# A change to a kernel

A Trainium2 kernel in raw Bass for eight cores. Each change is traced through the code before it is run; then its result is given, and at the end why.

## The inputs

From the reference program:

~~~python
D_MODEL = 2048
BATCH = 4
SEQ = 2048
DEPTH = 1
GRID_W = 64
CTX_LEN = 256
HEAD_DIM = 128
N_Q_HEADS = 12
N_KV_HEADS = 4
Q_PER_KV = N_Q_HEADS // N_KV_HEADS
N_FOURIER_GROUPS = 4
FOURIER_GROUP_DIM = 128
ATTN_WIDTH = N_Q_HEADS * HEAD_DIM
KV_WIDTH = N_KV_HEADS * HEAD_DIM
FOURIER_WIDTH = N_FOURIER_GROUPS * FOURIER_GROUP_DIM
IN_WIDTH = ATTN_WIDTH + 2 * KV_WIDTH + FOURIER_WIDTH
MIX_WIDTH = ATTN_WIDTH + FOURIER_WIDTH
D_FF = 4 * D_MODEL
Q_BLOCK = 128
ROPE_THETA = 10000.0
ROPE_AXIS_DIM = HEAD_DIM // 2
N_MOD = 6
EPS = 1e-6
kernel_name = "hybrid_gqa_fourier_dit_prefix_layer"
def setup_inputs(seed: int = 0) -> dict:
    key = jax.random.key(seed)
    ks = jax.random.split(key, 16)
    f32 = jnp.float32
    n = lambda k, shape, s: jax.random.normal(k, shape, f32) * s
    return {
        "x": n(ks[0], (BATCH, SEQ, D_MODEL), 1.0),
        "c": n(ks[1], (BATCH, D_MODEL), 1.0),
        "ctx": n(ks[2], (BATCH, CTX_LEN, D_MODEL), 1.0),
        "c_ctx": n(ks[3], (D_MODEL,), 1.0),
        "w_ada": n(ks[4], (DEPTH, D_MODEL, N_MOD * D_MODEL), D_MODEL ** -0.5),
        "b_ada": n(ks[5], (DEPTH, N_MOD * D_MODEL), 0.02),
        "norm1_g": 1.0 + n(ks[6], (DEPTH, D_MODEL), 0.02),
        "w_in": n(ks[7], (DEPTH, D_MODEL, IN_WIDTH), D_MODEL ** -0.5),
        "q_norm_g": 1.0 + n(ks[8], (DEPTH, HEAD_DIM), 0.02),
        "k_norm_g": 1.0 + n(ks[9], (DEPTH, HEAD_DIM), 0.02),
        "w_fourier": n(ks[10], (DEPTH, N_FOURIER_GROUPS, FOURIER_GROUP_DIM, FOURIER_GROUP_DIM), FOURIER_GROUP_DIM ** -0.5),
        "w_out": n(ks[11], (DEPTH, MIX_WIDTH, D_MODEL), MIX_WIDTH ** -0.5),
        "norm2_g": 1.0 + n(ks[12], (DEPTH, D_MODEL), 0.02),
        "w_mlp1": n(ks[13], (DEPTH, D_MODEL, D_FF), D_MODEL ** -0.5),
        "w_mlp2": n(ks[14], (DEPTH, D_FF, D_MODEL), D_FF ** -0.5),
        "final_norm_g": 1.0 + n(ks[15], (D_MODEL,), 0.02),
    }
~~~

## The kernel

This version passes the check below. Parts that the changes do not touch are left out, as marked.

~~~python
import heapq
from itertools import chain
import numpy as np
from contextlib import ExitStack
import concourse.bass as bass
import concourse.mybir as mybir
from concourse.bass_utils import run_bass_kernel_spmd
F32 = mybir.dt.float32
BF16 = mybir.dt.bfloat16
ALU = mybir.AluOpType
AF = mybir.ActivationFunctionType
AX = mybir.AxisListType
D = 2048
# ... lines 14 to 18 left out
EPS = 1e-6
# ... lines 20 to 22 left out
TAIL = {'pe': 0.164, 'act': 0.12, 'dve': 0.09, 'pool': 0.15, 'sp': 0.0}
# ... lines 24 to 27 left out
class Rec:
    def __init__(self, nc):
        self.nc = nc
        self.ops = []
        self.base = {}
        self.dma_cnt = {}
        self.level = 0.0
        self.lag = 0
    def buf(self, name, off, shape, dt=F32):
# ... lines 37 to 66 left out
    def add(self, eng, fn, reads=(), writes=(), dur=0.1, dma=None, nbytes=0, level=None, after=(), far=((), ())):
# ... lines 68 to 75 left out
        self.ops.append(dict(i=i, eng=eng, fn=fn, r=r, w=w, dur=dur, dma=dma, nbytes=nbytes, ev=ev, after=after,
                             prio=(self.level if level is None else level, i + self.lag)))
# ... lines 78 to 84 left out
    def mms(self, items, level=None, more=False):
        dur = 0.0
        for o, l, r, a, b in items:
            n = self.fs(r)
            c = max(n / 2.4 + 1.5, 26) / 1e3
            if r.dtype == F32:
                c *= 4
            if l.shape[1] == 32:
                c /= 4
            dur += c
        if items[0][1].shape[1] == 32:
            dur += 0.2
        def fn(e):
            for o, l, r, a, b in items:
                ins = e.matmul(o, lhsT=l, rhs=r, start=a, stop=b, skip_group_check=more)
            return ins
        self.add('pe', fn, [x for it in items for x in (it[1], it[2])], [it[0] for it in items], dur, level=level)
    def acc(self, out, pairs, step=4, level=None):
        n = len(pairs)
        for k in range(0, n, step):
            self.mms([(out, l, r, q == 0, q == n - 1) for q, (l, r) in list(enumerate(pairs))[k:k + step]], level)
    def trs(self, items, ident, level=None):
# ... lines 107 to 111 left out
    def act(self, out, in_, func, scale=1.0, bias=None, accum=None, level=None):
        kw = {}
        reads, writes = [in_], [out]
        dur = 0.051 + self.fs(in_) / 1.2e3
        if not isinstance(scale, float):
            reads.append(scale)
            dur += 0.108
        if bias is not None:
            kw['bias'] = bias
            if not isinstance(bias, float):
                reads.append(bias)
        if accum is not None:
            kw['accum_out'] = accum
            writes.append(accum)
            dur += 0.19
        self.add('act', lambda e: e.activation(out=out, in_=in_, func=func, scale=scale, **kw), reads, writes, dur, level=level)
    def tt(self, out, a, b, op, eng='dve', level=None):
        n = self.fs(out)
        if eng == 'dve':
            half = not self.inps(a, b) and all(x.dtype == BF16 for x in (out, a, b))
            dur = (n / (2 if half else 1) + 80 + 58 * self.inps(a, b)) / 960.
        else:
            dur = 0.25 + n * 1.85e-3
        self.add(eng, lambda e: e.tensor_tensor(out=out, in0=a, in1=b, op=op), [a, b], [out], dur, level=level)
    def stt(self, out, a, s, b, op0, op1, level=None):
        self.add('dve', lambda e: e.scalar_tensor_tensor(out=out, in0=a, scalar=s, in1=b, op0=op0, op1=op1),
                 [a, b] + ([] if isinstance(s, float) else [s]), [out], (self.fs(out) + 64 + 58 * self.inps(a, b)) / 960., level=level)
    def ts(self, out, a, s1, s2, op0, op1=None, level=None):
        kw = {} if op1 is None else dict(op1=op1)
        self.add('dve', lambda e: e.tensor_scalar(out=out, in0=a, scalar1=s1, scalar2=s2, op0=op0, **kw),
                 [a] + [s for s in (s1, s2) if s is not None and not isinstance(s, float)], [out],
                 (self.fs(out) / (1 if self.inps(a) else 2) + 64) / 960., level=level)
    def copy(self, out, in_, eng='dve', level=None):
        if eng == 'act':
            self.add('act', lambda e: e.copy(out=out, in_=in_), [in_], [out], 0.051 + self.fs(in_) / 1.2e3, level=level)
        else:
            self.add('dve', lambda e: e.tensor_copy(out=out, in_=in_), [in_], [out], (self.fs(out) + 50) / 960., level=level)
    def inps(self, *aps):
        return any(self.base[a.tensor.name][0] == 'P' for a in aps)
    def memset(self, out, v, eng='dve', level=None):
        self.add(eng, lambda e: e.memset(out, v), [], [out], 0.1, level=level)
    def dma(self, q, out, in_, key, load=True, level=None, after=(), far=((), ())):
        nb = 4 * 128 * (self.fs(out) if load else self.fs(in_))
        return self.add(q, lambda e: e.dma_start(out=out, in_=in_), [] if load else [in_], [out] if load else [],
                        0.55 if q == 'pool' else 0.45, dma=key, nbytes=nb, level=level, after=after, far=far)
    def graph(self):
# ... lines 158 to 162 left out
        index = {s: {c: k for k, c in enumerate(sorted(cuts[s]))} for s in cuts}
        lastw = {s: [None] * len(index[s]) for s in cuts}
        rd = {s: [[] for _ in index[s]] for s in cuts}
        for op in self.ops:
            i, eng, deps = op['i'], op['eng'], {}
# ... lines 168 to 219 left out
        for _ in range(PASSES):
# ... lines 221 to 230 left out
    def list_schedule(self, took):
# ... lines 232 to 251 left out
        while len(order) < len(ops):
# ... lines 253 to 263 left out
            while pend[e] and pend[e][0][0] <= t:
                _, p, i = heapq.heappop(pend[e])
# ... lines 266 to 270 left out
            done = free[e] + TAIL[e]
            if op['dma'] is not None:
                issued[e].append((free[e], i))
                done = free[e] + took[i]
            op['t1'] = done
            order.append(op)
            for q in succ[i]:
                if i not in ops[q]['pre']:
                    est[q] = max(est[q], free[e])
                else:
                    same = ops[q]['eng'] == e and op['dma'] is None
                    to = ops[q]['eng']
# ... lines 283 to 287 left out
    def plan(self):
# ... lines 289 to 296 left out
        for op in self.order:
            eng = op['eng']
# ... lines 299 to 328 left out
    def emit(self, stack):
# ... lines 330 to 334 left out
        dsem = {k: stack.enter_context(nc.semaphore('d_' + str(k))) for k in self.dma_cnt}
        per = {e: [o for o in self.order if o['eng'] == e] for e in ENGS}
        def run(name, eng):
            for op in per[name]:
                for kind, a, b, q in op['waits']:
                    if kind == 1:
                        eng.wait_ge(esem[a], self.sig[q])
                    else:
                        eng.wait_ge(dsem[a], b)
                ins = op['fn'](eng)
                if op['dma'] is not None:
                    ins.then_inc(dsem[op['dma']], 16)
                elif op['i'] in self.sig:
                    ins.then_inc(esem[name], 1)
            if name == 'sp':
                for k, v in self.dma_cnt.items():
                    if k.startswith('out'):
                        eng.wait_ge(dsem[k], v)
        with nc.Block() as block:
            @block.tensor
            def _(e):
                run('pe', e)
            @block.scalar
            def _(e):
                run('act', e)
            @block.vector
            def _(e):
                run('dve', e)
            @block.gpsimd
            def _(e):
                run('pool', e)
            @block.sync
            def _(e):
                run('sp', e)
ORDER = [8, 14, 10, 12, 9, 15, 11, 13, 0, 6, 2, 4, 1, 7, 3, 5, 16, 17]
KSEQ = [4, 5, 8, 7, 9, 6, 10, 0, 11, 1, 12, 2, 13, 3, 14, 15, 16, 17]
KORDER = [ORDER[n] for n in KSEQ if n < 16]
NPAIR = 32
GROUPS = [10, 9, 9, 4]
KH = max(GROUPS)
QUADS = (3, 0, 1, 2)
DORDER = [(0, 1, 2, 3, 4, 5, 6, 7), (7, 6, 1, 0, 3, 2, 5, 4), (0, 1, 2, 3, 4, 5, 6, 7)]
# ... lines 377 to 382 stand in the diff
        [(12, 4, 'pool', 2), (0, 4, 'dve', 4), (4, 4, 'dve', 4), (8, 4, 'dve', 4)],
        [(12, 4, 'pool', 2), (0, 4, 'dve', 4), (4, 4, 'dve', 4), (8, 4, 'dve', 4)]]
CB = {}
CF = {}
def _slots():
    o = 0
    for n, w in (('ident', 128), ('ones', 128), ('selb', 384), ('dft2', 16), ('rr2', 8)):
        CB[n] = (o, w)
        o += w
    CB['_'] = (o, 0)
# ... lines 393 to 396 left out
    CF['_'] = (o, 0)
_slots()
def build_program():
    nc = bass.Bass("TRN2", target_bir_lowering=False)
    R = Rec(nc)
    def din(name, shape, dt=F32):
        return nc.dram_tensor(name, list(shape), dt, kind="ExternalInput").ap()
    xt_d = din("xt", [18 * 128, 2048])
    xo_d = din("xo", [2 * 128, 16 * 512])
    wada_d = din("w_ada", [48 * 128, 16 * 256])
# ... lines 407 to 413 stand in the diff
    wf_d = din("w_f", [128, 512])
    cb_d = din("cb", [128, CB['_'][0]])
    cf_d = din("cf", [128, CF['_'][0]])
    ropek_d = din("rope_k", [8 * 128, 256])
    ropeq_d = din("rope_q", [128, 1024])
    ct_d = din("dft_c", [128, 4 * 512])
    st_d = din("dft_s", [128, 4 * 512])
    idf_d = din("ident", [128, 128])
    rr_d = din("dft_r", [1, 4 * 512])
    ccsc_d = din("dft_ch", [128, 256])
    mid_d = nc.dram_tensor("mid", [32 * 128, 512], F32, kind="Internal").ap()
    out_d = nc.dram_tensor("out", [2 * 16 * 128, 512], F32, kind="ExternalOutput").ap()
    with ExitStack() as st:
        slab_bytes = 207 * KB + 768
        st.enter_context(nc.sbuf_tensor("slab", [128, slab_bytes // 4], F32))
        R.sb0 = nc.sbuf_base - slab_bytes
        psum = [st.enter_context(nc.psum_tensor("ps_%d" % b, [128, 512], F32)) for b in range(8)]
        PS = [p[:, :] for p in psum]
        for b in range(8):
            R.base[PS[b].tensor.name] = ('P', b * 2048)
        PSB = [p[:, :].bitcast(BF16) for p in psum]
        o = [0]
        def small(name, shape, dt=F32):
            n = int(np.prod(shape)) * (2 if dt == BF16 else 4)
            b = R.buf(name, o[0], shape, dt)
            o[0] += -(-n // 32) * 32
            return b
        cb = small('cb', [CB['_'][0]], BF16)
        cf = small('cf', [CF['_'][0]])
        modcol = small('modcol', [6, 16, 2])
        gs = small('gs', [16, 2])
        gs2 = small('gs2', [16])
        stat = small('stat', [18, 6])
        qst = small('qst', [16, 12])
        rcol = small('rcol', [4, 2])
        buc = small('buc', [4])
# ... lines 450 to 455 stand in the diff
        SQA = small('sqa', [512])
        o_sqa = o[0] - 2 * KB
        assert o[0] <= 11.5 * KB, o[0]
        def cbv(n):
            return cb[:, CB[n][0]:CB[n][0] + CB[n][1]]
        def cfv(n):
            return cf[:, CF[n][0]:CF[n][0] + CF[n][1]]
        ident, ones = cbv('ident'), cbv('ones')
        dft2, rr2 = cbv('dft2'), cbv('rr2')
# ... lines 465 to 467 left out
        def at(name, kb, shape, dt=F32):
            return R.buf(name, int((kb - 0.5 if kb < 144 else kb) * KB), shape, dt)
        H = [at('h_%d' % i, 12 + 4 * i, [16, 128], BF16) for i in range(8)]
        WU = at('wu', 60, [16, 512], BF16)
        WV = at('wv', 76, [16, 512], BF16)
        WK = at('wk', 92, [16, 512], BF16)
# ... lines 474 to 476 left out
        HF = [at('hf_%d' % i, 52 + 4 * i, [16, 128], BF16) for i in range(2)]
        qT = [at('qT_%d' % i, kb, [4, 1024], BF16) for i, kb in enumerate((76, 92, 100))]
        mixF = at('mixF', 84, [4, 1024], BF16)
# ... lines 480 to 484 left out
        XS = [at('xs_%d' % i, kb, [16, 128]) for i, kb in enumerate((144, 152, 160, 192, 176, 184))]
        XI = [4, 1, 5, 2, 0, 3, 0, 1, 2, 3, 0, 1, 2, 3, 0, 1, 1, 0]
        SQ = [at('sqx_%d' % i, kb, [16, 128], BF16) for i, kb in enumerate((168, 200))]
        Y = [at('y_%d' % i, 176 + 2 * i, [512]) for i in range(4)]
        YL = Y + [at('yl_%d' % i, kb, [512]) for i, kb in enumerate((186, 190, 172, 174))]
        YK = [at('yk_%d' % i, kb, [512]) for i, kb in enumerate((168, 170, 174))]
# ... lines 491 to 495 left out
        BK, BKC, BVD = [at(n, 194 + 2 * i, [512]) for i, n in enumerate(('bk', 'bkc', 'bvd'))]
        BQ = [R.buf('bq_0', o_sqa, [512]), at('bq_1', 196, [512])]
        ROP = [at('rope_%d' % i, 200 + i, [2, 128]) for i in range(2)]
        RQ = [at('ropeq_%d' % i, 198 + 6 * i, [4, 128]) for i in range(2)]
        ROG = [at('ropeg_%d' % i, 202 + i, [256]) for i in range(2)]
        UA = at('ua', 204, [512])
        CT = at('dftc', 144, [4, 512], BF16)
        ST = at('dfts', 148, [4, 512], BF16)
        AB = [at('ab_%d' % i, 156 + i, [512], BF16) for i in range(4)]
        WCS = at('wcs', 204, [3, 4, 128], BF16)
        RR = at('rr', 152, [4, 512], BF16)
        WFT = at('wft', 156, [512])
# ... lines 508 to 514 stand in the diff
        H21 = [at('h2_1', 140, [4, 512], BF16), at('h2_2', 192, [12, 512], BF16)]
        SQN = [at('sqn_%d' % i, 204 + i, [512], BF16) for i in range(2)]
        SQB = at('sqb', 206, [512], BF16)
        TMP = [BV, cf[:, CF['qg'][0]:CF['qg'][0] + 512]]
        HSA = at('hs_a', 144, [8, 512], BF16)
        HS1 = at('hs_1', 152, [8, 512], BF16)
        HS2 = at('hs_2', 176, [8, 512], BF16)
        WC = [at('wc_%d' % i, 60 + 8 * i, [4, 8, 128], BF16) for i in range(2)]
        WRAW = [at('wr_%d' % i, 12 + 5 * i, [2, KH, 128], BF16) for i in range(4)]
        WSUM = [at('ws_%d' % i, 32 + 2.5 * i, [KH, 128], BF16) for i in range(4)]
        A2 = [at('a2_%d' % i, kb, [KH, 512], BF16) for i, kb in enumerate((76, 86, 96, 42, 108, 118, 128))]
        AL = at('al', 52, [8, 512], BF16)
        PL = [A2[c][:, KH - 1, :] for c in range(7)] + [AL[:, i, :] for i in range(8)] + [at('al_1', 188, [512], BF16)]
        PLS = [PL[7:11], PL[11:15], PL[0:4], PL[4:7] + PL[15:16]]
        TT = ([at('tt_%d' % i, kb, [512]) for i, kb in enumerate((106, 184, 186, 204))] + TMP + [SQA])
        W2L = [at('wl_%d' % i, kb, [n, 8, 128], BF16) for i, (kb, n) in enumerate(((140, 2), (200, 2), (138, 1), (12, 5), (108, 2), (76, 4)))]
        AR = [at('ar_%d' % i, (60 + 2 * i) if i < 8 else (36 + 2 * i), [512]) for i in range(12)]
        AF_ = {k: at('accf_%d' % i, kb, [4, 512]) for i, (k, kb) in enumerate((((0, 0), 60), ((1, 0), 68), ((0, 2), 144), ((1, 2), 152),
                                                                            ((0, 1), 160), ((0, 3), 168), ((1, 1), 176), ((1, 3), 192)))}
        TN = [at('tn_%d' % i, 96 + 2 * i, [512]) for i in range(2)]
        def ACCF(tg, d):
            return AF_[tg, d // 4][:, d % 4, :]
        def ACC(tg, d):
            return A1[:, d, :] if tg else A0[d // 8][:, d % 8, :]
        def H2(tg, k):
            if tg == 0:
                return H20[:, k, :]
            return H21[0][:, k, :] if k < 4 else H21[1][:, k - 4, :]
        def rows(t, i, n=128):
            return t[i * n:(i + 1) * n, :]
        cnt = {}
        def rot(name, n):
            cnt[name] = cnt.get(name, -1) + 1
            return cnt[name] % n
        R.level = 0
# ... lines 550 to 556 left out
        def ada(i, slots, key, dlevel, level, banks, after=(), parts=1):
# ... lines 558 to 580 left out
        def bias_rows(w, bank, level, br=BR):
# ... lines 582 to 586 left out
        def bias_bc(sel, bank, dst, br=BR):
# ... lines 588 to 593 left out
        def load_win(cbk, dst, key, level, after=()):
# ... lines 595 to 601 left out
        last = []
        for i in range(8):
            last = ada(8 + i, AD0, 'ada', 0.0, 0.0, [7, 6], last)
            if i % 2 == 0:
                last = load_quarter(WV, wv_d, i // 2, 'wv', 0.0, last)
        def evac(out, in_, which, n=2):
# ... lines 608 to 623 left out
        def qk(bank, y, rstd, bias, rope, g2, dst, late=False, slot=None, on_act=False):
# ... lines 625 to 656 left out
        def uprime(n):
            t = ORDER[n]
            R.level = 0.95
            s3, ha, hb, x, hf = stat[:, n, :], hs[n - 1], hs[n], XS[XI[n]], HF[n // 2 % 2]
# ... lines 661 to 680 left out
        NLATE = 8
        def vu(n):
# ... lines 683 to 688 left out
            sq = SQ[n % 2 if n < NLATE else 0]
# ... lines 690 to 692 left out
            s3 = stat[:, n, :]
# ... lines 694 to 736 left out
        last = load_win(3, WK, 'wk', 0.1, last)
        links = {n: keys[n]() for n in range(NF)}
        for q in range(4):
            last = load_quarter(WU, wu_d, q, 'wu', 0.1, last)
# ... lines 741 to 748 left out
        for i in range(8):
            last = ada(i, AD0[0:2], 'adz', 0.2, 0.5, [7, 6], last, 2)
# ... lines 751 to 764 left out
        R.level = 1.6
# ... lines 766 to 818 left out
        def q_block(cbk, pbanks, tbanks, tiles=range(8)):
            w = WQ[cbk % 2]
            bq = BQ[cbk % 2]
            if cbk:
                bias_rows(w, tbanks[rot('tq', len(tbanks))], R.level)
                bias_bc(selb[0], tbanks[rot('tq', len(tbanks))], bq)
            for t in tiles:
                h, rstd = hslot[t]
                b = pbanks[rot('pq', len(pbanks))]
                R.acc(PS[b], [(h[:, k, :], w[:, k, :]) for k in range(16)])
                yield qk(b, Y[rot('yd', 4)], rstd, bq, RQ[t // 4][:, t % 4, :], qg2, qT[cbk][:, :, t * 128:(t + 1) * 128])
        def load_rq(i):
            R.dma('sp', RQ[i].rearrange("p k n -> p (k n)"), ropeq_d[:, 512 * i:512 * (i + 1)], 'ropeq%d' % i)
        load_rq(0)
        load_rq(1)
        R.level = 1.8
        done = None
        for out in q_block(0, [0, 1, 2], [6, 7], range(4)):
            if done:
                done(6 + rot('tq', 2))
            done = out
        done(6 + rot('tq', 2))
        load_wq(1, 1.85)
        def side():
            q = chain(q_block(0, [6, 7], [7, 6], range(4, 8)), q_block(1, [6, 7], [7, 6]), q_block(2, [6, 7], [7, 6]))
            na, nq, done = 23, 0, None
            for u in range(24):
                while nq < 20 and nq < 2 + u:
                    if done:
                        done(6 + rot('tq', 2))
                    done = next(q)
                    nq += 1
                    if nq == 4:
                        load_wq(2, 1.95)
                if nq == 20 and done:
# ... lines 854 to 872 stand in the diff
            kv = hd // 3
            q = qT[hd // 4][:, hd % 4, qg * 512:(qg + 1) * 512]
            ob = [3 + rot('ob', 3) for _ in range(2)]
            for ci, ch in enumerate(ORDER):
                sb = rot('sb', 3)
                pt = PT[rot('pt', 7)]
                if ci in (4, 13):
# ... lines 880 to 885 stand in the diff
                R.lag = 0
                for f in range(2):
                    R.mms([(PS[ob[f]][:, i * 129:(i + 1) * 129], pt[:, (2 * f + i) * 128:(2 * f + i + 1) * 128], V[:, ci, kv, 0:129],
                            ci == 0 and i == 0, ci == 17 and i == 1) for i in range(2)])
            ot = OT[u % 2]
            for f in range(2):
                o3 = PS[ob[f]][:, 0:258].rearrange("p (i d) -> p i d", i=2)
                rc = rcol[:, rot('rc', 4), :]
                R.add('dve', lambda e, o_=rc.unsqueeze(2), i_=o3[:, :, 128:129]: e.reciprocal(out=o_, in_=i_), [o3], [rc], 0.1)
                for i in range(2):
                    R.stt(ot[:, 2 * f + i, :], o3[:, i, 0:128], rc[:, i:i + 1], BV[:, kv * 128:(kv + 1) * 128], ALU.mult, ALU.add)
            def out(ot=ot, q=q):
                b = 6 + rot('tq', 2)
                R.trs([(PSB[b][:, i * 128:(i + 1) * 128], ot[:, i, :]) for i in range(4)], ident)
# ... lines 900 to 990 stand in the diff
                self.P, self.Q, self.R = [PS[3 * (n % 2) + i] for i in range(3)]
                self.rhs = dict(m5=b22, m2=b11, m3=b3, m4=b4, m1=b1, m6=b6, m7=b7)
                wa, wb = WRAW[2 * (n % 2)], WRAW[2 * (n % 2) + 1]
                half = lambda w, i: w.rearrange("p a k n -> p (a k n)")[:, i * kh * 128:(i + 1) * kh * 128]
                self.a22, self.a11, self.a12, self.a21 = half(wa, 0), half(wa, 1), half(wb, 0), half(wb, 1)
                self.w = wa, wb
            def load(self, i):
                n = 2 * self.kh * 128
                return R.dma('pool', self.w[i].rearrange("p a k n -> p (a k n)")[:, 0:n], self.src[:, n * i:n * i + n], 'wr%d' % (2 * (self.n % 2) + i))
            def sums(self):
                n = self.kh * 128
                self.s1, self.s5, self.s2 = [flat(WSUM[rot('ws', 4)])[:, 0:n] for _ in range(3)]
                R.tt(self.s1, self.a11, self.a22, ALU.add)
                R.tt(self.s5, self.a11, self.a12, ALU.add)
                R.tt(self.s2, self.a21, self.a22, ALU.add)
                R.tt(self.a12, self.a22, self.a12, ALU.subtract)
                R.tt(self.a21, self.a11, self.a21, ALU.subtract)
            def product(self, bank, w, m, start, stop):
                r = self.rhs[m]
                for k in range(0, self.kh, 4):
                    R.mms([(bank, w[:, i * 128:(i + 1) * 128], r[i], start and i == 0, stop and i == self.kh - 1)
                           for i in range(k, min(k + 4, self.kh))], more=not start)
            def first(self):
                self.s, self.r = temp(), temp()
                self.product(self.P, self.a22, 'm4', True, True)
                R.copy(self.s, self.P, 'act')
            def second(self):
                self.product(self.Q, self.a11, 'm3', True, True)
                R.tt(self.s, self.s, self.Q, ALU.add)
            def mid(self):
                self.product(self.R, self.s1, 'm1', True, True)
                self.take_r()
                self.product(self.P, self.s5, 'm5', False, True)
                self.take_12()
                self.product(self.Q, self.s2, 'm2', False, True)
                self.take_21()
            def last(self):
                self.product(self.P, self.a12, 'm7', False, True)
# ... lines 1029 to 1034 stand in the diff
                self.dst = dst
                super().__init__(n, rows(w1_d, pair), 8, pick(*B11), pick(*B22), pick(*B12), pick(*two(HSA)), pick(*two(HS1)), pick(*two(HS2)), pick(*B21))
            def take_r(self):
                R.copy(self.r, self.R, 'act')
            def take_12(self):
                t = temp()
                R.tt(t, self.P, self.s, ALU.subtract)
                squared(self.dst[2], t, t)
            def take_21(self):
                R.tt(self.s, self.Q, self.s, ALU.subtract)
                squared(self.dst[3], self.s, self.s)
            def take_11(self):
                t = temp()
                R.tt(t, self.r, self.P, ALU.subtract)
                squared(self.dst[0], t, t)
            def take_22(self):
                R.tt(self.r, self.r, self.Q, ALU.subtract)
                squared(self.dst[1], self.r, self.r)
                if len(self.dst) == 7:
                    a2_sums(self.dst)
        class Down(Unit):
            def __init__(self, n, g, d, kh):
                self.d, self.g = d, g
                pick = lambda c: [A2[c][:, i, :] for i in range(kh)]
                super().__init__(n, rows(w2_d, 8 * g + d), kh, *[pick(c) for c in (0, 1, 2, 3, 4, 5, 6)])
                self.spots = [(0, d), (1, d), (0, d + 8), (1, d + 8)]
                self.end = g == len(GROUPS) - 2
                self.slot = 0 if self.end else 4 * PLACE[g][DORDER[g].index(d)]
                self.at = [ACCF(*k) if self.end else AR[self.slot + i] for i, k in enumerate(self.spots)]
                self.col = [f(d + 8 * i) for f in (gcol, ncol) for i in range(2)]
# ... lines 1065 to 1070 left out
            def keep(self, i):
                if not self.end and not (self.g == 0 and self.d in STAY):
                    tg, d = self.spots[i]
                    t = tg * 16 + d
                    R.dma('sp', rows(mid_d, t), self.at[i], 'as%d' % (self.slot + i), load=False, far=((), (t,)))
            def take(self, i, c, src):
                R.stt(self.at[i], src, self.col[c], self.at[i], ALU.mult, ALU.add)
            def take_r(self):
                self.take(0, 0, self.R)
                self.take(3, 1, self.R)
                self.take(1, 2, self.s)
                self.take(2, 3, self.s)
            def take_12(self):
                self.take(1, 0, self.P)
                self.keep(1)
            def take_21(self):
                self.take(2, 1, self.Q)
                self.keep(2)
            def take_11(self):
                self.take(0, 2, self.P)
                self.keep(0)
            def take_22(self):
                self.take(3, 3, self.Q)
                self.keep(3)
        units = []
        base = 0
        plain = NPAIR - GROUPS[-1]
# ... lines 1098 to 1104 left out
        def load(i, half):
            if i < len(units):
                if half == 0:
                    made[i] = units[i][0](i, *units[i][1:])
                return made[i].load(half)
        def load_late(k, after=()):
# ... lines 1111 to 1144 left out
        def stage_b(d, tg, lo=0, hi=512):
# ... lines 1146 to 1149 left out
        for n, (tg, lo, hi) in enumerate(PARTS):
            w = hi - lo
            for d in range(16):
# ... lines 1153 to 1157 left out
                else:
                    sq = SQN[rot('sqn', 2)][:, lo:hi]
# ... lines 1160 to 1189 left out
def _consts():
# ... lines 1191 to 1203 left out
    half = []
    for h in range(2):
# ... lines 1206 to 1224 left out
        s1 = np.zeros((128, 128), f)
        s0[0::32] = 1.0
        s1[1::32] = 1.0
        o = CB['selb'][0]
        cb[:, o:o + 384] = np.concatenate([s0, s1, s1 - s0], axis=1)
        o = CB['dft2'][0]
        cb[:, o:o + 16] = np.concatenate([C[:, 512:514], S[:, 512:514]], axis=1).reshape(4, 128, 4).transpose(1, 0, 2).reshape(128, 16)
        o = CB['rr2'][0]
        cb[0, o:o + 8] = rr[:, 512:514].reshape(8)
        half.append(dict(dft_c=tab(C), dft_s=tab(S), dft_r=np.ascontiguousarray(rr[:, 0:512].reshape(1, 2048).astype(f)), cb=cb,
                         rope_k=np.ascontiguousarray(rope[order].astype(f).reshape(16, 128, 128)[KORDER].reshape(8, 2, 128, 128).transpose(0, 2, 1, 3).reshape(1024, 256)),
                         rope_q=np.ascontiguousarray(rope[order[0:1024]].astype(f).reshape(8, 128, 128).transpose(1, 0, 2).reshape(128, 1024))))
    _CONST_CACHE.update(half=half, ch=np.ascontiguousarray(ch.astype(f)))
    return _CONST_CACHE
def _in_maps(x, c, ctx, c_ctx, w_ada, b_ada, norm1_g, w_in, q_norm_g, k_norm_g, w_fourier,
             w_out, norm2_g, w_mlp1, w_mlp2, final_norm_g):
    K = _consts()
    f = np.float32
    A = lambda a: np.ascontiguousarray(np.asarray(a, dtype=f))
    x, c, ctx, c_ctx = A(x), A(c), A(ctx), A(c_ctx)
    perm = np.concatenate([np.arange(a * 64 + g * 32, a * 64 + g * 32 + 32) for g in range(2) for a in range(2)])
    swap = np.concatenate([np.arange(64, 128), np.arange(0, 64)])
    def cols(w, n):
        w = np.asarray(w, dtype=f)
        return A(w.reshape(16, 128, -1, n).transpose(2, 1, 0, 3)).reshape(-1, 16 * n)
    win = A(w_in[0]).copy()
    for hd in range(16):
        win[:, hd * 128:(hd + 1) * 128] = win[:, hd * 128 + perm]
# ... lines 1253 to 1258 stand in the diff
    for g, size in enumerate(GROUPS[:-1]):
        q = t2[at:at + size].transpose(4, 2, 3, 1, 0, 5).reshape(8, 128, 4, size * 128)[:, :, list(QUADS)]
# ... lines 1261 to 1267 stand in the diff
    for g in (q_norm_g[0], k_norm_g[0]):
        g = np.asarray(g, dtype=f)[perm]
        gg.append(np.broadcast_to(np.concatenate([g, g[swap]])[None, :], (128, 256)))
    maps = []
    for core in range(8):
        b, h = core // 2, core % 2
        order = _order(h)
        xb = x[b][order]
        tile = lambda a: a.reshape(-1, 128, 16, 128).transpose(0, 3, 2, 1).reshape(-1, 2048)
        cf = np.zeros((128, CF['_'][0]), f)
        put = lambda n, a: cf.__setitem__((slice(None), slice(CF[n][0], CF[n][0] + CF[n][1])), a)
        put('g1', col(norm1_g[0]))
        put('g2', col(norm2_g[0]))
        put('fg', col(final_norm_g))
        put('bada', np.asarray(b_ada[0], dtype=f).reshape(96, 128).T)
        put('c', np.stack([c[b], c_ctx], axis=0).reshape(2, 16, 128).transpose(2, 1, 0).reshape(128, 32))
# ... lines 1284 to 1287 left out
        m = dict(shared)
        m.update(K['half'][h])
        m.update(ident=np.eye(128, dtype=f), xt=A(np.concatenate([tile(xb), tile(ctx[b])], axis=0)),
                 xo=A(xb[0:1024].reshape(2, 512, 16, 128).transpose(0, 3, 2, 1)).reshape(256, 8192), cf=cf)
        maps.append(m)
    return maps
def unpack(results):
    out = np.zeros((BATCH, SEQ, D), np.float32)
    for core in range(8):
        b, h = core // 2, core % 2
        o = np.asarray(results[core]["out"]).reshape(2, 16, 128, 512).transpose(0, 3, 1, 2).reshape(NOWN, D)
# ... lines 1299 to 1306 left out
~~~

## The check

Each version is built for the chip and then run in the instruction-level simulator with its race detector on. The run must end, and the outputs must be finite and agree with the reference within bounds. A version can fail by a data race, a semaphore race, a deadlock, NaN or inf, wrong values, a read of memory that it has not written, or a refusal by the build. The simulator fills memory that was never written with NaN and refuses most reads of bytes that still belong to an earlier tile.

## Change 1, to the kernel above

~~~diff
--- before.py
+++ after.py
@@ -377,6 +377,8 @@
 STAY = (6, 7)
 PLACE = [(0, 1, 2, 0, 1, 2, 0, 1), (1, 0, 2, 1, 0, 2, 1, 0)]
 BETWEEN = {(1, 0): (2,), (2, 0): (0, 1, 3)}
+KO = [4, 5, 6, 7, 0, 1, 2, 3, 12, 13, 14, 15, 8, 9, 10, 11]
+NSTR = 6
 PARTS = [(0, 0, 512), (1, 0, 256), (1, 256, 384), (1, 384, 512)]
 LAST = [[(12, 4, 'pool', 1), (0, 4, 'dve', 2), (4, 4, 'dve', 2), (8, 4, 'dve', 2)],
         [(12, 4, 'pool', 1), (0, 4, 'dve', 2), (4, 4, 'dve', 2), (8, 4, 'dve', 2)],
@@ -407,7 +409,7 @@
     win_d = din("w_in", [4 * 128, 16 * 512])
     wv_d = din("w_v", [128, 16 * 512])
     wu_d = din("w_u", [128, 16 * 512])
-    wout_d = din("w_out", [4 * 128, 16 * 512])
+    wout_d = din("w_out", [8 * 128, 4 * 1024])
     w1_d = din("w1", [NPAIR * 128, 4 * 1024])
     w2_d = din("w2", [(len(GROUPS) - 1) * 8 * 128, 4 * KH * 128])
     w2l_d = din("w2l", [128, 16 * 1024])
@@ -450,6 +452,7 @@
         dft2s = small('dft2s', [16], BF16)
         BV = small('bv', [512])
         ng = small('ng', [16])
+        ng1 = small('ng1', [16])
         st_ = small('silu', [16, 2], BF16)
         shp = small('shp', [16, 32], BF16)
         IDF, RHO = [R.buf(n_, o[0] + 512 * i, [128]) for i, n_ in enumerate(('identf', 'rho'))]
@@ -508,7 +511,9 @@
         CCS = at('ccs', 158, [256])
         PT = [at('pt_%d' % i, (168, 169, 170, 171, 172, 173, 206)[i], [512], BF16) for i in range(7)]
         OT = [at('ot_%d' % i, 174 + i, [4, 128], BF16) for i in range(2)]
-        WO = [at('wo_%d' % i, 12 + 16 * i, [16, 512], BF16) for i in range(4)]
+        OB = {c: at('ob_' + c, kb, [8, 512], BF16) for c, kb in (('b4', 42), ('b1', 50), ('b6', 58), ('b3', 66), ('b7', 192))}
+        OTT = [at('os_%d' % i, 160 + 2 * i, [512]) for i in range(3)]
+        SQA2 = at('sqa2', 200, [512])
         A0 = [at('acc_0', 144, [8, 512]), at('acc_1', 176, [8, 512])]
         A1 = at('acc_2', 108, [16, 512])
         H20 = at('h2_0', 160, [16, 512], BF16)
@@ -854,19 +859,23 @@
                     done(6 + rot('tq', 2))
                     done = None
                 yield
-                while na < 48 and na - 23 < min(1.2 * u, 12 + 1.0 * (u - 10)):
+                while na < 48 and na - 23 < min(1.2 * u, 12 + 1.3 * (u - 10)):
                     ada(na, AD1, 'adb', 2, 2, [6, 7])
                     na += 1
-                if u == 11 or u >= 20:
-                    c, half = (2, None) if u == 11 else ((3, 0, 1, 1)[u - 20], None if u < 22 else u - 22)
-                    for e in range(2):
-                        if half in (None, e):
-                            R.dma('pool', WO[c][:, 8 * e:8 * e + 8, :].rearrange("p k n -> p (k n)"), rows(wout_d, c)[:, 4096 * e:4096 * (e + 1)], 'wo%d_%d' % (c, e))
                 yield
         R.level = 2
         SC = float(128) ** -0.5
         late = []
         sides = side()
+        def mix(k, tg):
+            return (qT + [mixF])[k // 4][:, k % 4, tg * 512:(tg + 1) * 512]
+        def osum(c, i):
+            a, b = KO[i], KO[8 + i]
+            x, y, op = dict(b4=((a, 0), (b, 0), ALU.subtract), b1=((a, 0), (b, 1), ALU.add), b6=((a, 0), (a, 1), ALU.add),
+                            b3=((b, 1), (a, 1), ALU.subtract), b7=((b, 0), (b, 1), ALU.add))[c]
+            R.tt(OB[c][:, i, :], mix(*x), mix(*y), op)
+        osums = [(19, c, i) for i in range(4) for c in ('b4', 'b6', 'b1', 'b3', 'b7')] + [(19, c, i) for i in range(4, 8) for c in ('b6', 'b4')]
+        osums += [(17 + i, c, i) for i in range(4, 8) for c in ('b3', 'b1', 'b7')]
         AHEAD = 60
         for u in range(2 * NQH):
             hd, qg = u // 8 * 4 + u % 4, u // 4 % 2
@@ -880,6 +889,8 @@
                     next(sides, None)
                 if ci == 2 and late:
                     late.pop(0)()
+                if ci > 2 and ci % 3 != 1 and osums and osums[0][0] <= u:
+                    osum(*osums.pop(0)[1:])
                 R.lag = -AHEAD
                 R.mms([(PS[sb], kT[:, kv, ch * 128:(ch + 1) * 128], q, True, True)])
                 R.act(pt, PS[sb], AF.Exp, scale=SC)
@@ -900,91 +911,9 @@
                 R.copy(q, PSB[b][:, 0:512])
             late.append(out)
         late.pop(0)()
-        R.level = 3
-        for tg in range(2):
-            for d in (8, 12, 0, 4):
-                dst = A1[:, d:d + 4, :] if tg else A0[d // 8][:, d % 8:d % 8 + 4, :]
-                R.dma('sp', dst.rearrange("p k n -> p (k n)"), rows(xo_d, tg)[:, d * 512:(d + 4) * 512], 'xo%d_%d' % (tg, d))
-        def square_sum(a, i, ps):
-            if i == 0:
-                R.act(SQA, a, AF.Square)
-                return
-            sq = SQN[rot('sqn', 2)]
-            R.act(sq, a, AF.Square)
-            if i < 14:
-                R.tt(SQB if i == 13 else SQA, SQA, sq, ALU.add, eng='pool')
-            if i == 13:
-                R.mms([(ps, ones, SQB, True, False)])
-            if i > 13:
-                R.mms([(ps, ones, sq, False, i == 15)])
-        def rstd_row(ps):
-            R.act(ps, ps, AF.Ln, scale=1.0 / D, bias=EPS)
-            R.act(ps, ps, AF.Exp, scale=-0.5)
-        def mix(k, tg):
-            return (qT + [mixF])[k // 4][:, k % 4, tg * 512:(tg + 1) * 512]
-        def norm2(tg):
-            rstd_row(PS[6 + tg])
-            for d in range(16):
-                s = rot('tmp', 2)
-                tm = TMP[s]
-                R.tt(tm, ACC(tg, d), PS[6 + tg], ALU.mult)
-                R.act(H2(tg, d), tm, AF.Identity, scale=gs2[:, d:d + 1], bias=modcol[:, 3, d, 0:1])
-        for tg in range(2):
-            for d in [(d_ + 8) % 16 for d_ in range(16)]:
-                R.level = 3
-                b = rot('db', 3)
-                R.acc(PS[b], [(WO[d // 4][:, k, (d % 4) * 128:(d % 4) * 128 + 128], mix(k, tg)) for k in range(16)])
-                a = ACC(tg, d)
-                R.stt(a, PS[b], modcol[:, 2, d, 0:1], a, ALU.mult, ALU.add)
-                square_sum(a, (d + 8) % 16, PS[6 + tg])
-            norm2(tg)
-        R.level = 3
-        for tg in range(2):
-            for d in (8, 12, 0, 4):
-                src = A1[:, d:d + 4, :] if tg else A0[d // 8][:, d % 8:d % 8 + 4, :]
-                R.dma('sp', mid_d[(tg * 16 + d) * 128:(tg * 16 + d + 4) * 128, :].rearrange("(g p) n -> p g n", p=128),
-                      src, 'ms%d_%d' % (tg, d), load=False, far=((), range(tg * 16 + d, tg * 16 + d + 4)))
-        h0, h21 = H20, H21[1]
-        B11, B21, B12, B22 = [h0[:, 0:4, :], h0[:, 4:8, :]], [h0[:, 8:12, :], h0[:, 12:16, :]], [H21[0], h21[:, 0:4, :]], [h21[:, 4:8, :], h21[:, 8:12, :]]
-        def two(buf):
-            return [buf[:, 0:4, :], buf[:, 4:8, :]]
-        def combine(dst, a, b, op):
-            for d_, a_, b_ in zip(dst, a, b):
-                R.tt(d_, a_, b_, op)
-        R.ts(ng, modcol[:, 5, :, 0], -1.0, None, ALU.mult)
-        R.level = 4
-        gcol, ncol = (lambda d: modcol[:, 5, d, 0:1]), (lambda d: ng[:, d:d + 1])
+        for _, c, i in osums:
+            osum(c, i)
         flat = lambda a: a.rearrange("p k n -> p (k n)")
-        def temp():
-            return TT[rot('tt', len(TT))]
-        def squared(dst, src, tmp):
-            R.act(tmp, src, AF.Relu)
-            R.act(dst, tmp, AF.Square)
-        def slots(j):
-            return [A2[c][:, j, :] for c in range(7)]
-        def a2_sums(of):
-            b11, b22, b12, b21, s1, s2, s3 = of
-            R.tt(s2, b11, b12, ALU.add)
-            R.tt(s3, b21, b22, ALU.add)
-            R.tt(b21, b11, b21, ALU.subtract)
-            R.tt(s1, b11, b22, ALU.add)
-            R.tt(b12, b22, b12, ALU.subtract)
-        for p in range(2):
-            R.dma('pool', WC[p].rearrange("p q k n -> p (q k n)"), rows(w1_d, p), 'wc%d' % p)
-        combine(two(HSA), B11, B21, ALU.subtract)
-        for tg in range(2):
-            for p in range(2):
-                for f in range(2):
-                    b = rot('ab', 6)
-                    qd = [QUADS.index(2 * f), QUADS.index(2 * f + 1)]
-                    R.acc(PS[b], [(WC[p][:, qd[k // 8], k % 8, :], H2(tg, k)) for k in range(16)])
-                    squared(A2[((0, 3), (2, 1))[tg][f]][:, p, :], PS[b], TT[rot('tc', 3)])
-        combine(two(HS1), B11, B22, ALU.add)
-        combine(B21, B21, B22, ALU.add)
-        combine(two(HS2), B11, B12, ALU.add)
-        combine(B12, B22, B12, ALU.subtract)
-        for p in range(2):
-            a2_sums(slots(p))
         class Unit:
             def __init__(self, n, src, kh, b11, b22, b3, b4, b1, b6, b7):
                 self.n, self.src, self.kh = n, src, kh
@@ -1029,6 +958,147 @@
                 self.take_11()
                 self.product(self.Q, self.a21, 'm6', False, True)
                 self.take_22()
+        R.level = 3
+        R.ts(ng1, modcol[:, 2, :, 0], -1.0, None, ALU.mult)
+        def spot(tg, d, n=1):
+            return A1[:, d:d + n, :] if tg else A0[d // 8][:, d % 8:d % 8 + n, :]
+        for tg, d, n in ((0, 8, 4), (0, 12, 4), (1, 0, 4), (0, 0, 4), (0, 4, 4), (1, 8, 1), (1, 9, 3), (1, 4, 4), (1, 12, 4)):
+            R.dma('sp', spot(tg, d, n).rearrange("p k n -> p (k n)"), rows(xo_d, tg)[:, d * 512:(d + n) * 512], 'xo%d_%d' % (tg, d))
+        def square_sum(a, i, ps, total=SQA):
+            if i == 0:
+                R.act(total, a, AF.Square)
+                return
+            sq = SQN[rot('sqn', 2)]
+            R.act(sq, a, AF.Square)
+            if i < 14:
+                R.tt(SQB if i == 13 else total, total, sq, ALU.add, eng='pool')
+            if i == 13:
+                R.mms([(ps, ones, SQB, True, False)])
+            if i > 13:
+                R.mms([(ps, ones, sq, False, i == 15)])
+        def rstd_row(ps):
+            R.act(ps, ps, AF.Ln, scale=1.0 / D, bias=EPS)
+            R.act(ps, ps, AF.Exp, scale=-0.5)
+        def norm2(tg):
+            rstd_row(PS[6 + tg])
+            for d in range(16):
+                s = rot('tmp', 2)
+                tm = TMP[s]
+                R.tt(tm, ACC(tg, d), PS[6 + tg], ALU.mult)
+                R.act(H2(tg, d), tm, AF.Identity, scale=gs2[:, d:d + 1], bias=modcol[:, 3, d, 0:1])
+        counts = [0, 0]
+        def ready(tg, d):
+            a, t = spot(tg, d)[:, 0, :], tg * 16 + d
+            square_sum(a, counts[tg], PS[6 + tg], SQA2 if tg else SQA)
+            counts[tg] += 1
+            R.dma('sp', rows(mid_d, t), a, 'al%d' % t, load=False, far=((), (t,)))
+        class Out(Unit):
+            def __init__(self, d):
+                part = lambda h, tg: [mix(k, tg) for k in KO[8 * h:8 * h + 8]]
+                pick = lambda c: [OB[c][:, i, :] for i in range(8)]
+                super().__init__(d, rows(wout_d, d), 8, part(0, 0), part(1, 1), *[pick(c) for c in ('b3', 'b4', 'b1', 'b6', 'b7')])
+                self.spots = [(0, d), (1, d), (0, d + 8), (1, d + 8)]
+                self.col = [w[:, d + 8 * i:d + 8 * i + 1] for w in (modcol[:, 2, :, 0], ng1) for i in range(2)]
+            def first(self):
+                self.s = OTT[rot('ott', 3)]
+                self.product(self.P, self.a22, 'm4', True, True)
+                R.copy(self.s, self.P, 'act')
+            def take(self, i, c, src, done=True):
+                tg, d = self.spots[i]
+                a = spot(tg, d)[:, 0, :]
+                R.stt(a, src, self.col[c], a, ALU.mult, ALU.add)
+                if done:
+                    ready(tg, d)
+            def take_r(self):
+                self.take(0, 0, self.R, False)
+                self.take(3, 1, self.R, False)
+                self.take(1, 2, self.s, False)
+                self.take(2, 3, self.s, False)
+            def take_12(self):
+                self.take(1, 0, self.P)
+            def take_21(self):
+                self.take(2, 1, self.Q)
+            def take_11(self):
+                self.take(0, 2, self.P)
+            def take_22(self):
+                self.take(3, 3, self.Q)
+            def plain(self, tg):
+                for nb, (wa, wb) in enumerate(((self.a11, self.a12), (self.a21, self.a22))):
+                    b = rot('db', 6)
+                    R.acc(PS[b], [((wa, wb)[i // 8][:, i % 8 * 128:i % 8 * 128 + 128], mix(KO[i], tg)) for i in range(16)])
+                    d = self.d + 8 * nb
+                    a = spot(tg, d)[:, 0, :]
+                    R.stt(a, PS[b], modcol[:, 2, d, 0:1], a, ALU.mult, ALU.add)
+                    ready(tg, d)
+        outs = [Out(d) for d in range(8)]
+        for d in range(8):
+            outs[d].d = d
+        for d in range(2):
+            outs[d].load(0)
+            outs[d].load(1)
+        outs[0].sums()
+        outs[0].first()
+        for d in range(NSTR):
+            u = outs[d]
+            if d > 1:
+                u.first()
+            if d:
+                outs[d - 1].last()
+                if d > 0:
+                    outs[d + 1].load(1)
+            else:
+                outs[1].first()
+            u.second()
+            u.mid()
+            if d + 1 < NSTR:
+                outs[d + 1].sums()
+            outs[d + 2].load(0)
+        outs[NSTR - 1].last()
+        outs[NSTR + 1].load(1)
+        for tg in range(2):
+            for d in range(NSTR, 8):
+                outs[d].plain(tg)
+            norm2(tg)
+        h0, h21 = H20, H21[1]
+        B11, B21, B12, B22 = [h0[:, 0:4, :], h0[:, 4:8, :]], [h0[:, 8:12, :], h0[:, 12:16, :]], [H21[0], h21[:, 0:4, :]], [h21[:, 4:8, :], h21[:, 8:12, :]]
+        def two(buf):
+            return [buf[:, 0:4, :], buf[:, 4:8, :]]
+        def combine(dst, a, b, op):
+            for d_, a_, b_ in zip(dst, a, b):
+                R.tt(d_, a_, b_, op)
+        R.ts(ng, modcol[:, 5, :, 0], -1.0, None, ALU.mult)
+        R.level = 4
+        gcol, ncol = (lambda d: modcol[:, 5, d, 0:1]), (lambda d: ng[:, d:d + 1])
+        def temp():
+            return TT[rot('tt', len(TT))]
+        def squared(dst, src, tmp):
+            R.act(tmp, src, AF.Relu)
+            R.act(dst, tmp, AF.Square)
+        def slots(j):
+            return [A2[c][:, j, :] for c in range(7)]
+        def a2_sums(of):
+            b11, b22, b12, b21, s1, s2, s3 = of
+            R.tt(s2, b11, b12, ALU.add)
+            R.tt(s3, b21, b22, ALU.add)
+            R.tt(b21, b11, b21, ALU.subtract)
+            R.tt(s1, b11, b22, ALU.add)
+            R.tt(b12, b22, b12, ALU.subtract)
+        for p in range(2):
+            R.dma('pool', WC[p].rearrange("p q k n -> p (q k n)"), rows(w1_d, p), 'wc%d' % p)
+        combine(two(HSA), B11, B21, ALU.subtract)
+        for tg in range(2):
+            for p in range(2):
+                for f in range(2):
+                    b = rot('ab', 6)
+                    qd = [QUADS.index(2 * f), QUADS.index(2 * f + 1)]
+                    R.acc(PS[b], [(WC[p][:, qd[k // 8], k % 8, :], H2(tg, k)) for k in range(16)])
+                    squared(A2[((0, 3), (2, 1))[tg][f]][:, p, :], PS[b], TT[rot('tc', 3)])
+        combine(two(HS1), B11, B22, ALU.add)
+        combine(B21, B21, B22, ALU.add)
+        combine(two(HS2), B11, B12, ALU.add)
+        combine(B12, B22, B12, ALU.subtract)
+        for p in range(2):
+            a2_sums(slots(p))
         class Up(Unit):
             def __init__(self, n, pair, dst):
                 pick = lambda *parts: [t[:, i, :] for t in parts for i in range(4)]
@@ -1253,6 +1323,8 @@
     col = lambda a: np.asarray(a, dtype=f).reshape(16, 128).T
     t1 = np.asarray(w_mlp1[0], dtype=f).reshape(2, 8, 128, NPAIR, 2, 128).transpose(3, 2, 4, 0, 1, 5).reshape(NPAIR, 128, 4, 1024)
     w1 = A(t1[:, :, list(QUADS)]).reshape(NPAIR * 128, 4096)
+    to = np.asarray(w_out[0], dtype=f).reshape(16, 128, 2, 8, 128)[KO].reshape(2, 8, 128, 2, 8, 128).transpose(4, 2, 3, 0, 1, 5).reshape(8, 128, 4, 1024)
+    wo = A(to[:, :, list(QUADS)]).reshape(1024, 4096)
     t2 = np.asarray(w_mlp2[0], dtype=f).reshape(NPAIR, 2, 128, 2, 8, 128)
     w2 = np.zeros((len(GROUPS) - 1, 8, 128, 4 * KH * 128), f)
     at = 0
@@ -1261,7 +1333,7 @@
         w2[g, :, :, 0:4 * size * 128] = q.reshape(8, 128, -1)
         at += size
     w2l = A(t2[at:].transpose(2, 3, 4, 1, 0, 5)).reshape(128, 16 * 1024)
-    shared = dict(w_ada=cols(w_ada[0], 256), w_in=cols(win[:, 0:2048], 512), w_v=cols(win[:, 2048:2560], 512), w_u=cols(win[:, 2560:], 512), w_out=cols(w_out[0], 512), w1=w1,
+    shared = dict(w_ada=cols(w_ada[0], 256), w_in=cols(win[:, 0:2048], 512), w_v=cols(win[:, 2048:2560], 512), w_u=cols(win[:, 2560:], 512), w_out=wo, w1=w1,
                   w2=w2.reshape(-1, 4 * KH * 128), w2l=w2l, w_f=A(np.asarray(w_fourier[0]).transpose(1, 0, 2)).reshape(128, 512),
                   dft_ch=K['ch'])
     gg = []
~~~

### Trace

1. Hunks in order.
   - Constants: `KO` and `NSTR = 6`.
   - `wout_d` becomes `[8 * 128, 4 * 1024]`.
   - `ng1` (64 bytes) joins the small area.
   - `WO` gives way to `OB` (five 8 KiB tiles at 42, 50, 58, 66, 192), `OTT` (three 2 KiB tiles at 160) and `SQA2` (200).
   - `side()` loses the `WO` loads, and its `ada` pacing goes from 1.0 to 1.3.
   - `mix`, `osum` and `osums` are added, with calls inside attention.
   - The plain output projection leaves and its helpers move. `Out(Unit)`, `ready` and a Strassen loop over banks 0-5 arrive, with `al%d` stores to `mid_d`.
   - The host packs `wo` by `KO` and `QUADS`.

2. Does `ng1` break `assert o[0] <= 11.5 * KB`? The `CB` widths sum to 664, so bf16 takes 1328 bytes, padded to 1344. The visible `CF` fields g1, g2, fg, bada and c, plus the 512 columns from `qg`, give 688 floats, 2752 bytes. Then modcol 768, gs 128, gs2 64, stat 448, qst 768, rcol 32, buc 32, dft2s 32, BV 2048, ng 64, ng1 64, silu 64, shp 1024 and SQA 2048. The total is 11680 against 11776. The `CF` field list itself is left out, so up to 96 further bytes are allowed; nothing printed exceeds that.

3. Do the new tiles overlap each other? `WRAW` covers 12-32 and `WSUM` 32-42. Then b4 is 42-50, b1 50-58, b6 58-66 and b3 66-74, all under the same half-KiB shift. `qT[0]` starts at 76. b7 is 192-200, `SQA2` 200-202, `SQN` 204-206, `SQB` 206-207. `OTT` 160-166 lies between `A0[0]` (144-160) and `PT` (168). Disjoint.

4. Does an `osum` overwrite live attention data? b4 overlaps `H[7]` at 40-44. The last q tile is traced: `nq < 2 + u` lets nq reach 20 at u = 18, in the half run at ci = 4, and `if nq == 20 and done` finishes it there. The first `osum` needs `osums[0][0] <= u`, that is u = 19. The old `WO` loads put 44-76 and 12-44 out of use by u = 20-23; placement of `WQ` is left out, but its last read also precedes u = 19. b7 overlaps `BQ[1]` at 196, whose block 1 ends at nq = 12, and `RQ[0]` at 198, used until nq = 16. `AD1` is not printed; a slot covering 192-200 would already clash with those two during the side work. Nothing printed shows a live overwrite.

5. Are the `osum` inputs final? Output u is copied to `q` at ci = 2 of u + 1, and `osum` runs only at ci > 2. Slots per u are ci 3, 5, 6, 8, 9, 11, 12, 14, 15, 17, so ten. u = 19 and 20 take the 20 entries with i < 4: heads 4-7 (last output u = 15) and 12-15 (`mixF`). u = 21 takes eight b6/b4 entries; the latest need is head 11, group 0, output u = 19, copied at u = 20. Then `(21, 'b3', 4)` needs head 8, group 1, output u = 20, copied at u = 21, ci = 2. i = 5 and 6 follow at 22 and 23. i = 7 carries 24 and falls to the flush after the final `late.pop(0)()`. Every source is written first.

6. Are the combinations right? `A2[((0, 3), (2, 1))[tg][f]]` fixes b11 = (half 0, tg 0), b21 = (half 1, tg 0), b12 = (half 0, tg 1), b22 = (half 1, tg 1). `a2_sums` gives b3 = b22-b12, b4 = b11-b21, b1 = b11+b22, b6 = b11+b12, b7 = b21+b22. `osum` with a in half 0 and b in half 1 yields the same five, passed as b3, b4, b1, b6, b7. One output block checked: C12 gets `-s` and `+P`. Here s = a22(b11-b21) + a11(b22-b12), and P is the first term plus (a11+a12)b22. The result is a11·b12 + a12·b22, correct.

7. Does the packed weight match? `to` has axes (d, p, n half, k half, k8, n), so quadrant = 2·n half + k half. `QUADS` (3, 0, 1, 2) places a22, a11, a12, a21 as `half(wa,0)`, `half(wa,1)`, `half(wb,0)`, `half(wb,1)` read them. The output tile is d + 8·n half, matching `spots`. `KO` permutes weight rows and `mix` alike. `load` takes 2048 columns per half out of 4096: in bounds. The cast is issued from `pool`, which the Trainium skill names as the queue for casting DMAs.

8. Is a weight half replaced while needed?
   - d = 0: `outs[1].first()`, second and mid of unit 0, `outs[1].sums()`, `outs[2].load(0)`. That replaces wa of unit 0, whose `last` reads only wb.
   - d = 1: `outs[0].last()` precedes `outs[2].load(1)`.
   - d = 2: `first`, `outs[1].last()`, `outs[3].load(1)`.
   - d = 5: `outs[4].last()`, `outs[6].load(1)`, no sums, `outs[7].load(0)`; then `outs[5].last()`, `outs[7].load(1)`.

   Units 6 and 7 never run `sums`, so `plain` reads raw quadrants. `WSUM` hands out 3 of 4 slots after the prior unit's mid products.

9. PSUM: units alternate banks 0-2 and 3-5, so `outs[d].first()` never starts in a bank where `outs[d-1].last()` still accumulates. The Trainium skill says `first_mm` clears a whole bank and quadrant; each start is in a bank whose earlier group has already been consumed. Banks 6 and 7 hold only the square sums.

10. Counts in `ready`: per tg, 6 units give 12 and `plain` gives 4, total 16. tg 0 reaches 12..15 in its `plain` pass and tg 1 after `norm2(0)`, so the shared `SQB` is used once per tg in turn. `SQA2` carries tg 1 partials through the interleave; `norm2(1)` overwrites it only afterwards via `H21[1]` (192-204). `norm2(0)` writes `H20` over a finished `OTT`.

11. Residuals: `xo` covers tg 0 by 8, 12, 0, 4 and tg 1 by 0, 8 (one), 9 (three), 4, 12: all 16 each. Every accumulator is stored after its last `take`: (1,d) after P, (2) after Q, (0) after m7, (3) after m6. The row `t = tg * 16 + d` keeps the old DRAM layout and the same `far` index.

12. Names and operands: `outs[d].d = d` supplies what `plain` reads; `Out.first` avoids the later-defined `temp`; `flat` stands before `Unit`. `ng1` is written before the first `take`. Pool additions stay in SBUF. Semaphores change by +1 `xo`, -8 `ms`, -8 `wo`; the 32 `al` keys already serve the final group's loads, so the net is -15; the total cannot be formed. Each new `al` key is used once in `ready`.

13. Forecast: no fault follows from the printed lines. The riskiest access is the early `OB` write over retired query buffers, closed by `osums[0][0] <= u` with first value 19 against the last q tile at u = 18. Residual risk lies in the unprinted `AD1` map, the `CF` widths, the semaphore total and bf16 rounding of the new sums.

Verdict before the run: it passes the check (chance of passing: 83 in 100).

### Result

The version passed the check. It also gave the right result on a Trainium2 chip.

## Why change 1 passed

A near version failed with a semaphore race:

~~~text
SemaphoreRace: SP (I-18445) waits for semaphore $164 d_ms2 >= 32, which can be met by SP (I-18410) (incremented it to 16), SP (I-18426) (incremented it to 32) and also by SP (I-18426) (incremented it to 32), SP (I-18442) (incremented it to 48): on hardware the wait may pass after either.
~~~

From that version to this one:

~~~diff
--- before.py
+++ after.py
@@ -992,5 +992,5 @@
             square_sum(a, counts[tg], PS[6 + tg], SQA2 if tg else SQA)
             counts[tg] += 1
-            R.dma('sp', rows(mid_d, t), a, 'ms%d' % rot('ms', 8), load=False, far=((), (t,)))
+            R.dma('sp', rows(mid_d, t), a, 'al%d' % t, load=False, far=((), (t,)))
         class Out(Unit):
             def __init__(self, d):
~~~

The easiest place to break is `ready`, which sends 32 row stores to `mid_d` as results finish. Units 0 to 5 make four calls each (24), and `plain` makes 2 x 2 x 2 = 8. Each `(tg, d)` is stored once, so `t = tg * 16 + d` is distinct and `'al%d' % t` gives every store its own semaphore, which, in the printed lines, only that store raises, to 16.

The near version used `'ms%d' % rot('ms', 8)`: eight semaphores, four stores each, with counts meant to reach 16, 32, 48 and 64. Nothing in `ready` makes one store wait for the store eight calls earlier. The message shows the result: `d_ms2 >= 32` can be met by I-18410 with I-18426, or by I-18426 with I-18442. The wait therefore does not prove that the first two landed. What SP does after I-18445 is not named; likely it issues a DMA that depends on a stored row or its buffer.

The deciding rule is in the message, and the Trainium skill's DMA page agrees: up to 16 engines finish independently, and DMAs in flight that share a semaphore can fill each other's count. The removed `'ms%d_%d'` stores had eight keys for eight stores. The reused `'wr%d'` key differs: a reload of a `WRAW` tile must first wait for readers of the previous load. The near version on a chip: not run.

The trace in hindsight. The deciding fact stands only in step 12: "Each new `al` key is used once." It is true of the printed lines, with 32 distinct values of `t`, but the step counted the keys without saying why sharing them would fail. Step 13 called the early `OB` write the riskiest access; the near version broke at the stores instead. Recounted: 11680 of 11776 bytes for the visible fields, ten slots per `u`, 16 residual tiles per `tg`, net -15 semaphores. Steps 2 and 4 leaned on unprinted `CF` fields, `AD1` and `WQ`; the pass settles that the small area fits, the semaphores suffice, no race or stale read arises there, and bf16 sums stay within the bounds.

To carry over. When a few grouped stores become many single ones, check whether stores sharing a completion semaphore can be in flight together; if a wait asks for only part of their total count, then unless each waits for the one before it on that semaphore, give every store its own.
